# A change to a kernel

A Trainium2 kernel in raw Bass. Each change is traced through the code before it is run; then its result is given, and at the end why.

## The inputs

From the reference program:

~~~python
D_MODEL = 1024
BATCH = 1
SEQ = 512
DEPTH = 1
DEC_BATCH = 8
DEC_SEQ = 1
PAST_LEN = 2048
PAGE_SIZE = 128
N_META = 16
HA = 8
DK_A = 128
DV_A = 128
D_A = HA * DV_A
D_QKV_A = 3 * D_A
CONV_W = 4
CHUNK = 64
HB = 8
DH_B = 128
D_B = HB * DH_B
Q_BLOCK = 128
SB_SCALE = DH_B ** -0.5
D_FF = (((8 * D_MODEL + 2) // 3 + 255) // 256) * 256
D_IN = D_QKV_A + D_A + 2 * HA + 3 * D_B + 2 * D_MODEL
EPS = 1e-6
F32 = jnp.float32
kernel_name = 'hybrid_gdn_stickbreaking_decode_step'
_drawn_inputs = setup_inputs
def setup_inputs(seed: int = 0) -> dict:
    key = jax.random.key(seed)
    ks = jax.random.split(key, 24)
    n_pages = PAST_LEN // PAGE_SIZE
    n_phys = (DEC_BATCH * n_pages * 5 + 3) // 4
    def nrm(k, shape, s):
        return jax.random.normal(k, shape, F32) * s
    page_table = jax.random.permutation(ks[6], n_phys)[:DEC_BATCH * n_pages].reshape(
        DEC_BATCH, n_pages).astype(jnp.int32)
    return {
        'x_prompt': nrm(ks[0], (BATCH, SEQ, D_MODEL), 1.0),
        'x_sample': nrm(ks[1], (DEC_BATCH, DEC_SEQ, D_MODEL), 1.0),
        'cache_k': nrm(ks[2], (DEPTH, n_phys, PAGE_SIZE, HB, DH_B), 1.0),
        'cache_v': nrm(ks[3], (DEPTH, n_phys, PAGE_SIZE, HB, DH_B), 1.0),
        'state_rec': nrm(ks[4], (DEPTH, DEC_BATCH, HA, DK_A, DV_A), 0.1),
        'state_conv': nrm(ks[5], (DEPTH, DEC_BATCH, CONV_W - 1, D_QKV_A), 1.0),
        'page_table': page_table,
        'meta_tokens': nrm(ks[7], (N_META, D_MODEL), 1.0),
        'norm_mix': 1.0 + nrm(ks[8], (DEPTH, D_MODEL), 0.01),
        'w_in': nrm(ks[9], (DEPTH, D_MODEL, D_IN), D_MODEL ** -0.5),
        'conv_w': nrm(ks[10], (DEPTH, CONV_W, D_QKV_A), CONV_W ** -0.5),
        'a_log': jnp.log(jax.random.uniform(ks[11], (DEPTH, HA), F32, 1.0, 16.0)),
        'dt_bias': -4.0 + nrm(ks[12], (DEPTH, HA), 0.5),
        'gdn_norm': 1.0 + nrm(ks[13], (DEPTH, DV_A), 0.01),
        'sb_bias': -6.0 + nrm(ks[21], (DEPTH, HB), 0.5),
        'w_pa': nrm(ks[14], (DEPTH, D_A, D_MODEL), D_A ** -0.5),
        'w_pb': nrm(ks[15], (DEPTH, D_B, D_MODEL), D_B ** -0.5),
        'w_o': nrm(ks[16], (DEPTH, D_MODEL, D_MODEL), D_MODEL ** -0.5),
        'norm_ffn': 1.0 + nrm(ks[17], (DEPTH, D_MODEL), 0.01),
        'w_ffn_in': nrm(ks[18], (DEPTH, D_MODEL, 2 * D_FF), D_MODEL ** -0.5),
        'w_ffn_out': nrm(ks[19], (DEPTH, D_FF, D_MODEL), D_FF ** -0.5),
        'norm_final': 1.0 + nrm(ks[20], (D_MODEL,), 0.01),
    }
def setup_inputs(seed=0):
    import zlib
    import numpy as np
    out = dict(_drawn_inputs(seed))
    spreads = {}
    factors = {'norm_mix': 3.907, 'gdn_norm': 8.0, 'sb_bias': 8.0, 'norm_ffn': 8.0, 'norm_final': 5.915}
    for name, (base, spread) in spreads.items():
        noise = np.random.default_rng([zlib.crc32(name.encode()), seed]).standard_normal(out[name].shape)
        drawn = base * np.exp(spread * noise) if base else spread * noise
        out[name] = __import__('jax').numpy.asarray(drawn.astype(out[name].dtype))
    for name, factor in factors.items():
        out[name] = (out[name] * factor).astype(out[name].dtype)
    return out
~~~

## The kernel

This version passes the check below. Parts that the changes do not touch are left out, as marked.

~~~python
from contextlib import ExitStack
import concourse.bass as bass
from concourse import mybir
F32 = mybir.dt.float32
F32R = mybir.dt.float32r
I32 = mybir.dt.int32
ALU = mybir.AluOpType
ACT = mybir.ActivationFunctionType
AX = mybir.AxisListType
P = 128
D = 1024
KT = D // P
META, SEQ, DB = 16, 512, 8
LP = META + SEQ
TOKENS = LP + DB
HALF = TOKENS // 2
KEPT = TOKENS - META
TT = 5
LAST = TOKENS - 4 * P
LASTP = LP - 4 * P
H = 8
PAGES, PAGE = 16, 128
CW = 4
D_FF = 2816
FT = D_FF // P
SCALE = float(P) ** -0.5
EPS = 1e-6
NQKV = 24
SEGS = 9
RING = 4
CONSTS = 6
# ... lines 32 to 38 stand in the diff
    for name, col in SEG_W:
# ... lines 40 to 47 left out
T_AB, T_Q, T_SEG = 0, 1, 9
T_PB = T_SEG + SEGS * KT
T_O = T_PB + KT
# ... lines 51 to 58 stand in the diff
    return "act"
READ_COUNT = []
for _t in range(TILES):
    READ_COUNT.append(sum(reader(u) == reader(_t) for u in range(_t + 1)))
# ... lines 63 to 66 left out
def piece_of(t):
    return t if t < T_FO else T_FO + 3 * (t - T_FO)
# ... lines 69 to 83 left out
_n = 0
# ... lines 85 to 88 left out
for (_s, _q), _pages in K_PAGES.items():
# ... lines 90 to 92 left out
    elif _s != "att":
        _half, _t = (len(_pages) + 1) // 2, max(KT * 2, KT * _s + 2 * _q - 1)
        K_ISSUE[_t // KT, _t % KT] = K_ISSUE.get((_t // KT, _t % KT), []) + _pages[:_half]
        K_ISSUE[_s, 2 * _q] = K_ISSUE.get((_s, 2 * _q), []) + _pages[_half:]
CONV_ORDER = [*range(H, 2 * H), *range(0, H), *range(2 * H, 3 * H)]
INVERT_AT = {(4, 0): range(0, 9), (4, 1): range(9, 20), (4, 2): range(20, 31)}
# ... lines 99 to 121 stand in the diff
    return sum(quad_ring(m) == quad_ring(n) for m in range(n + 1))
def quad_before(n):
    return max((m for m in range(n) if quad_ring(m) == quad_ring(n)), default=None)
# ... lines 125 to 136 stand in the diff
def fr(v):
    return v.bitcast(F32R)
def build(nc, io):
    with ExitStack() as ctx:
# ... lines 141 to 146 left out
        def sem(name):
            return ctx.enter_context(nc.semaphore(name))
        ps = ctx.enter_context(nc.psum_tensor("ps", [P, 8, 512], F32))
        xn, xn2 = twins("xn", [P, KT, TOKENS])
        obT, obT2 = twins("obT", [P, H, TOKENS])
        wring, wring2 = twins("wring", [P, RING, KT * P])
        kring, kring2 = twins("kring", [P, RING, D])
        vring, vring2 = twins("vring", [P, RING, D])
        qv, qv2 = twins("qv", [P, 4, D])
        qbc, qbc2 = qv[:, 0:2, :], qv2[:, 0:2, :]
        vacc, vacc2 = qv[:, 2:4, :], qv2[:, 2:4, :]
        rows, rows2 = twins("rows", [P, D])
# ... lines 159 to 164 left out
        ident = sb("ident", [P, P])
# ... lines 166 to 169 left out
        lvl, lvl2 = twins("lvl", [P, 7, P])
        selv = sb("selv", [P, H])
        qdram = nc.dram_tensor("qdram", [DB, D], F32).ap()
        cols = sb("cols", [P, 32])
# ... lines 174 to 181 left out
        R, R2 = twins("R", [P, 21056])
        def at(o, *shape):
            n = 1
            for s in shape:
                n *= s
            v = R[:, o:o + n]
            if len(shape) == 2:
                v = v.rearrange("p (a b) -> p a b", a=shape[0])
            return v
        A8 = KT * TOKENS
# ... lines 192 to 209 left out
        cT = at(0, NQKV, TOKENS)
        oaT = at(0, H, TOKENS)
# ... lines 212 to 219 left out
        lsmall = lvl[:, 0:5, :].rearrange("p a n -> p (a n)")
# ... lines 221 to 226 left out
        Lm = {32: in_heads(kring, 2), 64: in_heads(kring, 3)}
        gm, QL, DC, O, osq = slot(6), slot(7), [in_heads(qbc, 0), slot(2)], in_heads(qbc, 1), slot(3)
        vnb, S = in_heads(vacc, 0), in_heads(vacc, 1)
        Tm = [in_heads(vring, 2), in_heads(vring, 0)]
# ... lines 231 to 237 stand in the diff
        xdram = [nc.dram_tensor(f"xdram{i}", [P, 1024], F32).ap() for i in range(2)]
        a4dram = nc.dram_tensor("a4dram", [H, 256], F32).ap()
# ... lines 240 to 270 stand in the diff
        onr = small[:, 10, :]
        srow = sb("srow", [1, P])
        dsm = sb("dsm", [P, 10, 64])
        krow, vrow = rows[64:P, 0:P], rows[64:P, P:2 * P]
# ... lines 275 to 289 left out
        w_used = sem("w_used")
        act_read = sem("act_read")
        dve_read = sem("dve_read")
# ... lines 293 to 298 left out
        va_c = sem("va_c")
# ... lines 300 to 302 left out
        v_sum, ob_s = sem("v_sum"), sem("ob_s")
        tok_t, tok_a, tok_d = sem("tok_t"), sem("tok_a"), sem("tok_d")
        k_out, v_out, c_out, r_out, y_out = [sem("k_out0"), sem("k_out1")], sem("v_out"), sem("c_out"), sem("r_out"), sem("y_out")
        s_s, s_z, s_abs, s_exp, s_ln, s_sp = (sem(n) for n in ("s_s", "s_z", "s_abs", "s_exp", "s_ln", "s_sp"))
        s_msp, s_c, s_arg, s_marg, s_w, s_av, s_o = (sem(n) for n in ("s_msp", "s_c", "s_arg", "s_marg", "s_w", "s_av", "s_o"))
# ... lines 308 to 322 left out
        t_in = [sem(f"t_in{i}") for i in range(4)]
# ... lines 324 to 330 stand in the diff
            return 16 * (n // RING + 1)
        pieces = weight_pieces()
        def done(t):
            return piece_of(t) + (3 if t >= T_FO else 1)
        def wait_read(eng, t):
            eng.wait_ge(act_read if reader(t) == "act" else dve_read, READ_COUNT[t])
        def w_load(sp, p):
            name, col, k0, k1, n = pieces[p]
            if p >= RING:
                sp.wait_ge(w_used, p - RING + 1)
            dst = wring[:, p % RING, :].rearrange("p (k n) -> p k n", k=KT)[:, 0:k1 - k0, 0:n]
            src = io[name][k0 * P:k1 * P, col:col + n].rearrange("(k p) n -> p k n", p=P)
            sp.dma_start(dst, src).then_inc(w_in_slot[p % RING], 16)
        def split_hi(act, t):
# ... lines 345 to 366 stand in the diff
            return ps[0:m, 2 * (t % 2):2 * (t % 2) + 2, 0:half_of(t)]
        def kept(v):
            return v[:, META:TOKENS]
        def halves(v):
            return v.rearrange("p (a b) -> p a b", a=2)
        def per_head(v, n):
            return v.unsqueeze(2).to_broadcast([v.shape[0], v.shape[1], n])
# ... lines 374 to 419 left out
        def _(sp):
# ... lines 421 to 447 left out
            def k_page(b, p):
# ... lines 449 to 452 left out
                sp.dma_start(kring[:, n % RING:n % RING + 1, :],
                             io["cache_k"][bass.ds(row, 1), :, :].rearrange("a p n -> p a n"))\
                  .then_inc(k_in[n % RING], 16)
                if p == 6 and b + 1 < DB:
                    spread_q(b + 1)
            def spread_q(b):
                if b >= 2:
                    sp.wait_ge(k_used, PAGES * (b - 1))
                sp.dma_start(qbc[:, b % 2, :], qdram[b:b + 1, :].to_broadcast([P, D])).then_inc(qb_in[b % 2], 16)
            def v_quad(n):
# ... lines 463 to 471 stand in the diff
                    sp.dma_start(ring[:, i:i + 1, :], io["cache_v"][bass.ds(row, 1), :, :].rearrange("a p n -> p a n"))\
# ... lines 473 to 539 left out
            for s in range(SEGS):
                for j in range(KT):
# ... lines 542 to 552 left out
                        decay_dma()
# ... lines 554 to 559 stand in the diff
                    for n in QUAD_ISSUE.get(t, ()):
# ... lines 561 to 572 left out
                if s == 1:
                    for i in range(2 * H):
                        for b, p in K_PAGES["att", i]:
# ... lines 576 to 581 stand in the diff
                    last_inverse()
                    get_inverse(3)
                if s == 4:
# ... lines 585 to 592 stand in the diff
            for t in range(TT):
                sp.wait_ge(tok_a, 2 * TT + t + 1)
                sp.wait_ge(tok_d, 2 * TT + t + 1)
                if t < 4:
                    sp.dma_start(io["y_prompt"][t * P:(t + 1) * P, :], ytok[:, t, :]).then_inc(y_out, 16)
                else:
                    sp.dma_start(io["y_sample"], ytok[0:DB, 4, :]).then_inc(y_out, 16)
# ... lines 600 to 606 left out
        def _(pe):
            mm, tr = nc.tensor.matmul, nc.tensor.transpose
# ... lines 609 to 630 left out
            def tile(t, src, ready=False):
                if t >= 2:
                    wait_read(pe, t - 2)
                m, k, n_k = pieces[piece_of(t)][4], 0, FT if t >= T_FO else KT
                a, n = first_token(t), half_of(t)
                for p in range(piece_of(t), done(t)):
                    pe.wait_ge(w_in_slot[p % RING], slot_value(p))
                    for kk in range(pieces[p][3] - pieces[p][2]):
                        if ready:
                            pe.wait_ge(xn_ready, kk + 1)
                        for i in range(2):
                            last = mm(ps[0:m, 2 * (t % 2) + i, 0:n], w_block(p, kk),
                                      src[:, k, a + i * n:a + i * n + n], start=(k == 0), stop=(k == n_k - 1))
                        k += 1
                    last.then_inc(w_used, 1)
            def tile_split(t, hi, lo, ready=None):
                if t >= 2:
                    wait_read(pe, t - 2)
# ... lines 649 to 663 stand in the diff
                    last.then_inc(w_used, 1)
            def cumulate(b):
# ... lines 666 to 671 left out
                mm(ps[:, 4, 0:P - H], ones[:, :], dsuf[:, 1, H:P], start=False, stop=True).then_inc(d_cum, 1)
# ... lines 673 to 687 left out
            def sum_v(b):
                pe.wait_ge(va_c, b - V_EARLY + 1)
                if b > V_EARLY:
                    pe.wait_ge(ob_s, b - V_EARLY)
# ... lines 692 to 698 stand in the diff
                    pe.wait_ge(tok_a, i - 1)
# ... lines 700 to 964 left out
            def sampled_step(j):
# ... lines 966 to 976 left out
                if j == 2:
                    pe.wait_ge(t_dve, T_VN + 1)
                    tr(ps[0:64, 4, P:2 * P], dsm[:, 3, :], ident[:, :])
                    tr(ps[0:64, 4, 2 * P:3 * P], dsm[:, 1, :], ident[:, :]).then_inc(t_pe, 1)
                    pe.wait_ge(t_dve, T_OSQ)
                    mm(ps[:, 5, 64:128], ones[:, :], dsm[:, 6, :], start=True, stop=True).then_inc(t_pe, 1)
                if j >= 4:
                    j -= 4
                    pe.wait_ge(t_act, 2)
                    pe.wait_ge(t_pool, j + 1)
                    pe.wait_ge(t_dve, T_ROWS)
                    for i in range(4):
# ... lines 989 to 996 stand in the diff
            transpose_x(0, xs0, xs0[:, 4, :])
            pe.wait_ge(par_in, 16 * 8)
            tr(ps[:, 6, 0:25], prow[0:25, :], ident[0:25, 0:25])
            tr(ps[:, 6, P:P + 96], crow[0:96, :], ident[0:96, 0:96]).then_inc(par_t, 1)
# ... lines 1001 to 1009 left out
            wait_read(pe, T_SEG - 1)
            pe.wait_ge(cb_c, 2)
            for h in range(H):
                m = tr(ps[0:DB, 6 + h // 4, (h % 4) * P:(h % 4) * P + P], qbT[:, h, LP:TOKENS], ident[:, :])
            m.then_inc(qr_t, 1)
# ... lines 1015 to 1032 stand in the diff
                        for n in QUAD_AT[s * KT + j]:
# ... lines 1034 to 1066 left out
                if s == 4:
                    wait_read(pe, T_SEG + 5 * KT - 2)
                    wait_read(pe, T_SEG + 5 * KT - 1)
# ... lines 1070 to 1077 stand in the diff
            pe.wait_ge(xt_a, 2 * KT)
# ... lines 1079 to 1084 left out
            pe.wait_ge(a_lo, 2 * KT + FT)
# ... lines 1086 to 1093 left out
        def _(act):
# ... lines 1095 to 1123 left out
            def weights(b):
                act.wait_ge(d_arg, b + 1)
# ... lines 1126 to 1137 stand in the diff
                nc.scalar.copy(dst[0:n, 0:512], ps[0:n, 2 * (i % 2), :]).then_inc(tok_a, 1)
# ... lines 1139 to 1226 left out
            def chunks():
# ... lines 1228 to 1250 left out
                for c in range(TT):
# ... lines 1252 to 1260 left out
                    for g in G2:
                        after("pe", c, "vn", g)
                        nc.scalar.copy(vnb[0:n, 4 * g:4 * g + 4, :], wide(4 + g, c, P)).then_inc(g_act, 1)
                    if c + 1 < TT:
                        decay_columns(c + 1)
                    after("dve", c, "ms")
# ... lines 1267 to 1272 stand in the diff
                           ps[:, 6 + g, 0:4 * n].rearrange("p (h j) -> p h j", h=4), ACT.Copy,
                           scale=cols[:, 24:25]).then_inc(g_act, 1)
# ... lines 1275 to 1279 left out
            def sampled_out():
                act.wait_ge(t_dve, T_ON)
# ... lines 1282 to 1295 left out
            for s in range(SEGS):
                for j in range(KT):
# ... lines 1298 to 1306 left out
                    elif s in (2, 3, 4):
# ... lines 1308 to 1345 left out
                            q_square(2 * n - 33)
# ... lines 1347 to 1363 stand in the diff
                if s == 1:
# ... lines 1365 to 1369 left out
                if s == 4:
# ... lines 1371 to 1378 stand in the diff
            copy_x(1, hT)
            def h_there(base):
                def wait(k):
                    act.wait_ge(dve_read, base + k + 1)
# ... lines 1383 to 1407 left out
        def _(dve):
# ... lines 1409 to 1414 left out
            def normalise(u, src, w0, rs):
                dve.wait_ge(sq_used, KT * (u + 1))
                a = META if u else 0
                rs = rs[:, a:TOKENS]
# ... lines 1419 to 1421 left out
                v.reciprocal(rs, rs).then_inc(rc_ready, 1)
# ... lines 1423 to 1429 stand in the diff
                if u == 1:
                    act_lo(dve, 2 * KT - 1, x_hi[KT - 1], x_full[KT - 1], x_lo[KT - 1])
            def k_page(b, p):
                n = b * PAGES + p
                dve.wait_ge(k_in[n % RING], slot_value(n))
# ... lines 1435 to 1450 left out
            def chain_sp(b):
                dve.wait_ge(d_ln, b + 1)
                if b >= 1:
                    dve.wait_ge(d_cum, b)
                v.scalar_tensor_tensor(dsp[:, :], dz[:, b % 4, :], 0.0, de[:, :], ALU.max, ALU.add)\
                    .then_inc(d_sp, 1)
                dve.wait_ge(d_sp, b + 1)
                src = dsp[:, :]
                for i, step in enumerate((H, 2 * H, 4 * H, 8 * H)):
                    dst = dsuf[:, i % 2, :]
                    v.tensor_copy(dst[:, P - step:P], src[:, P - step:P])
                    v.tensor_tensor(dst[:, 0:P - step], src[:, 0:P - step], src[:, step:P], ALU.add).then_inc(d_suf, 1)
                    dve.wait_ge(d_suf, 4 * b + i + 1)
                    src = dst
            def chain_arg(b):
                dve.wait_ge(d_cum, b + 1)
                v.tensor_tensor(dz[:, b % 4, :], dz[:, b % 4, :], ps[:, 4, 0:P], ALU.subtract).then_inc(d_arg, 1)
# ... lines 1468 to 1600 left out
            def chunks():
# ... lines 1602 to 1653 left out
                for c in range(TT):
# ... lines 1655 to 1699 left out
                    v.tensor_tensor(O[0:n, :, :], O[0:n, :, :], per_head(onr[0:n, 2 * H:3 * H], P), ALU.mult)\
# ... lines 1701 to 1706 stand in the diff
                    ins.then_inc(t_dve, 1)
                    count[0] += 1
                    dve.wait_ge(t_dve, count[0])
                def bh(x):
                    return x.rearrange("p (b h) -> p b h", h=H)
# ... lines 1712 to 1719 stand in the diff
                step(v.tensor_tensor(bh(t1), of(2), bh(t1), ALU.subtract))
                step(v.tensor_tensor(vn, t1, be, ALU.mult))
                step(v.tensor_tensor(t2, sqk[:, :, 0], eg, ALU.mult))
# ... lines 1723 to 1735 stand in the diff
                            r = 16 * j + 4 * i + r4
                            m = v.scalar_tensor_tensor(st[:, r, :], st[:, r, :], eg[:, r:r + 1],
                                                       ps[:, 4 + i % 2, r4 * P:r4 * P + P], ALU.mult, ALU.add)
                        m.then_inc(t_dve, 1)
# ... lines 1740 to 1756 left out
            v.memset(R[:, 2 * A8:2 * A8 + P], 0.0).then_inc(kpad, 1)
            dve.wait_ge(qr_t, 1)
# ... lines 1759 to 1765 stand in the diff
# ... lines 1766 to 1769 left out
                for q in range(4):
# ... lines 1771 to 1777 left out
# ... lines 1778 to 1792 stand in the diff
# ... lines 1793 to 1806 left out
                if s == 4:
# ... lines 1808 to 1810 left out
                    for i in range(6):
                        dve.wait_ge(co_t, i + 1)
# ... lines 1813 to 1825 stand in the diff
                    split_lo(dve, T_O)
            act_lo(dve, KT - 1, m_hi[KT - 1], m_full[KT - 1], m_lo[KT - 1])
            split_lo(dve, T_O + 1)
# ... lines 1829 to 1838 left out
            for n in range(FT + 1):
                if n < FT:
                    split_lo(dve, T_FI + 2 * n + 2)
                    if n < FT - 1:
                        split_lo(dve, T_FI + 2 * n + 3)
                if n >= 1:
                    act_lo(dve, 2 * KT + n - 1, h_hi[n - 1], h_full[n - 1], h_lo[n - 1])
# ... lines 1846 to 1852 stand in the diff
                dve.wait_ge(w_used, done(T_FO + n))
                v.tensor_tensor(halves(kept(hT[:, n, :])), halves(kept(hT[:, n, :])), pair(T_FO + n), ALU.add)\
                    .then_inc(dve_read, 1)
                if n + 2 < KT:
                    split_lo(dve, T_FO + n + 2)
            dve.wait_ge(dve_read, READ_COUNT[T_FO + KT - 1])
# ... lines 1859 to 1862 left out
        def _(pool):
            g_ = nc.gpsimd
# ... lines 1865 to 1986 left out
            for c in range(TT):
# ... lines 1988 to 2000 left out
                g_.tensor_tensor(osq[0:n, :, :], O[0:n, :, :], O[0:n, :, :], ALU.mult).then_inc(g_pool, 1)
# ... lines 2002 to 2004 left out
            def masked_rows(j):
# ... lines 2006 to 2023 stand in the diff
AB_X, AB_G, AB_B, AB_END, AB_DEND = 4, 6, 5, 10, 6
N_ROWS, N_END = 3, 13
T_VN, T_OSQ, T_ROWS, T_ON, T_S0 = 5, 9, 11, 13, 13
# ... lines 2027 to 2039 left out
def kernel(**inputs):
# ... lines 2041 to 2045 left out
    for name, shape in _VIEWS.items():
        a = _np.ascontiguousarray(inputs[name]).reshape(shape)
        arrays[f"in_{name}"] = a
        io[name] = nc.dram_tensor(f"in_{name}", shape, mybir.dt.from_np(a.dtype), kind="ExternalInput").ap()
    io["state_conv3"] = io["state_conv"].rearrange("(b i) n -> b i n", i=3)
    for name, shape, _ in _OUTS:
        io[name] = nc.dram_tensor(f"out_{name}", shape, F32, kind="ExternalOutput").ap()
# ... lines 2053 to 2055 left out
~~~

## The check

Each version is built for the chip and then run in the instruction-level simulator with its race detector on. The run must end, and the outputs must be finite and agree with the reference within bounds. A version can fail by a data race, a semaphore race, a deadlock, NaN or inf, wrong values, a read of memory that it has not written, or a refusal by the build. The simulator fills memory that was never written with NaN and refuses most reads of bytes that still belong to an earlier tile.

## Change 1, to the kernel above

~~~diff
--- before.py
+++ after.py
@@ -32,7 +32,7 @@
 NEG = -1.0e30
 C_QKV, C_Z, C_AB, C_Q, C_K, C_V, C_GA, C_GB = 0, 3072, 4096, 4112, 5136, 6160, 7184, 8208
 SEG_W = [("w_in", C_K), ("w_in", C_V), ("w_in", C_QKV + D), ("w_in", C_QKV), ("w_in", C_QKV + 2 * D),
-         ("w_in", C_Z), ("w_in", C_GA), ("w_pa", 0), ("w_in", C_GB)]
+         ("w_in", C_Z), ("w_in", C_GA), ("w_in", C_GB), ("w_pa", 0)]
 def weight_pieces():
     out = [("w_in", C_AB, 0, KT, 2 * H)]
     out += [("w_in", C_Q + P * n, 0, KT, P) for n in range(KT)]
@@ -51,8 +51,9 @@
 T_FI = T_O + KT
 T_FO = T_FI + 2 * FT
 TILES = T_FO + KT
+FIRST_SPLIT = T_SEG + 5 * KT
 def reader(t):
-    if T_SEG + 7 * KT <= t < T_SEG + 8 * KT or T_PB <= t < T_FI or t >= T_FO:
+    if T_SEG + 8 * KT <= t < T_FI or t >= T_FO:
         return "dve"
     if T_FI <= t < T_FO:
         return "act" if (t - T_FI) % 2 == 0 else "dve"
@@ -99,23 +100,23 @@
 KN_SS = {**{h: h + 1 for h in range(H)}, H: H + 1}
 def conv_at(u):
     return T_SEG + 2 * KT + u
-SOFT_AT = {(0, 5): 0, (1, 4): 1, (2, 0): 2, (2, 3): 3, (2, 7): 4, (6, 0): 5, (6, 4): 6, (8, 0): 7}
-SUMS_AT = {(0, 6): 0, (1, 5): 1, (2, 0): 2, (2, 5): 3, (3, 1): 4, (6, 0): 5, (6, 5): 6, (8, 0): 7}
-WEIGHT_AT = {(1, 1): 0, (1, 7): 1, (2, 1): 2, (2, 7): 3, (3, 3): 4, (6, 1): 5, (6, 6): 6, (8, 1): 7}
-SP_AT = {(0, 3): 0, (1, 2): 1, (2, 0): 2, (2, 2): 3, (3, 0): 4, (6, 0): 5, (6, 2): 6, (8, 0): 7}
-ARG_AT = {(1, 0): 0, (1, 3): 1, (2, 0): 2, (2, 3): 3, (3, 1): 4, (6, 0): 5, (6, 2): 6, (8, 0): 7}
+SOFT_AT = {(0, 5): 0, (1, 4): 1, (2, 0): 2, (2, 3): 3, (2, 7): 4, (6, 0): 5, (6, 4): 6, (7, 2): 7}
+SUMS_AT = {(0, 6): 0, (1, 5): 1, (2, 0): 2, (2, 5): 3, (3, 1): 4, (6, 0): 5, (6, 4): 6, (7, 2): 7}
+WEIGHT_AT = {(1, 1): 0, (1, 7): 1, (2, 1): 2, (2, 7): 3, (3, 3): 4, (6, 2): 5, (6, 6): 6, (7, 4): 7}
+SP_AT = {(0, 3): 0, (1, 2): 1, (2, 0): 2, (2, 2): 3, (3, 0): 4}
+SP_TILE = {(6, 0): 5, (6, 4): 6, (7, 2): 7}
+ARG_AT = {(1, 0): 0, (1, 3): 1, (2, 0): 2, (2, 3): 3, (3, 1): 4}
+ARG_TILE = {(6, 1): 5, (6, 5): 6, (7, 3): 7}
 QUADS = 4
 V_EARLY = 0
-QUAD_TILES = [8 * 5 + 2, 8 * 5 + 4, 8 * 5 + 6]
-QUAD_TILES += sorted([*range(8 * 6, 8 * 8 + 7), *range(8 * 6 + 2, 8 * 8 + 7, 4)])
+QUAD_TILES = [41, 42, 43, 44, 44, 45, 45, 46, 46, 47] + [i for i in range(8 * 6, 8 * 8 + 7) if i != 8 * 7 + 3]
 QUAD_AT = {}
 for _n, _t in enumerate(QUAD_TILES):
     QUAD_AT.setdefault(_t, []).append(_n)
 N_HALF = 2 * V_EARLY * QUADS
 N_QUAD = (DB - V_EARLY) * QUADS
-FIRST_LATE = 3
 def quad_ring(n):
-    return 1 if n < FIRST_LATE else (n - FIRST_LATE) % 2
+    return n % 2
 def quad_of(n):
     return V_EARLY + n // QUADS, n % QUADS
 def quad_use(n):
@@ -125,12 +126,7 @@
 QUAD_ISSUE = {}
 for _n in range(N_QUAD):
     _m = quad_before(_n)
-    if _n == 0:
-        _t = 8 * 5
-    elif _n == FIRST_LATE:
-        _t = 8 * 6
-    else:
-        _t = QUAD_TILES[_m] + 1
+    _t = 8 * 5 if _m is None else QUAD_TILES[_m] + 1
     QUAD_ISSUE.setdefault(max(_t, max(QUAD_ISSUE, default=0)), []).append(_n)
 LAST_QUAD = {QUAD_TILES[n]: quad_of(n)[0] for n in range(QUADS - 1, N_QUAD, QUADS)}
 SUM_V_AT = {t + 1: b for t, b in LAST_QUAD.items()}
@@ -231,7 +227,7 @@
         Um = [in_heads(vring, 3), in_heads(vring, 1)]
         U4 = lsmall[:, 0:P].rearrange("p (h j) -> p h j", h=H)
         vflat = vring[:, 2:4, :].rearrange("p a n -> p (a n)")
-        ztmp = vflat[:, 0:2 * TOKENS].rearrange("p (a t) -> p a t", a=2)
+        ztmp = vacc[:, 1, :].rearrange("p (a t) -> p a t", a=2)
         vhalf = qv[:, 2:4, :].rearrange("p a n -> p (a n)")[:, SB_ALL:SB_ALL + 512]
         qsq = [vacc[:, :, :].rearrange("p a n -> p (a n)")[:, LP * i:LP * i + LP] for i in range(3)]
         adram = nc.dram_tensor("adram", [P, 1024], F32).ap()
@@ -240,31 +236,41 @@
         x4dram = nc.dram_tensor("x4dram", [H, 256], F32).ap()
         cvt = vacc[:, 1, 64:64 + NQKV * DB].rearrange("p (n b) -> p n b", b=DB)
         st = at(G0, 64, P)
-        ksel = vring[64:P, 0:2, :].rearrange("p a (r j) -> p (a r) j", r=8)
-        sgA = at(A8, KT, TOKENS)
-        sgB = at(2 * A8, KT, TOKENS)
-        mT = at(3 * A8, KT, TOKENS)
-        hT = at(0, KT, TOKENS)
-        xs1, xs1_end = at(A8, TT - 1, D), at(4 * A8 + 2 * TOKENS, D)
-        hid = at(A8, FT, TOKENS)
-        gtmp = at(A8 + FT * TOKENS, 2, TOKENS)
+        def masked_keys(a):
+            return cT[64:P, 2 * H + a, 0:512].rearrange("p (r j) -> p r j", r=4)
+        obdram = nc.dram_tensor("obdram", [P, H, 512], F32).ap()
+        obR = at(A8, H, TOKENS)
+        sgA = at(2 * A8, KT, TOKENS)
+        sgB = at(3 * A8, KT, TOKENS)
+        mT = sgA
+        hT = at(A8, KT, TOKENS)
+        xs1, xs1_end = at(0, TT - 1, D), at(4 * A8 + 2 * TOKENS, D)
+        gtmp = at(0, 2, TOKENS)
         sq1 = at(3 * A8 + TT * D, 2, TOKENS)
         rstd1 = at(3 * A8 + TT * D + 2 * TOKENS, TOKENS)
-        ytok = at(A8, TT, D)
-        whi, wlo = vring2, wring2
+        ytok = at(2 * A8, TT, D)
+        def w_high(p, n):
+            return qbc2[:, p % 2, 0:n] if p < T_O else vring2[:, p % RING, 0:n]
+        wlo = wring2
         def flat(buf):
             return buf[:, :, :].rearrange("p a n -> p (a n)")
         def cut(buf, n, o=0):
             return [buf[:, o + i * TOKENS:o + (i + 1) * TOKENS] for i in range(n)]
         def low_parts(ob, r, k, q, va, lv, ro):
-            return (cut(r, KT, 3 * A8), cut(flat(ob), KT),
-                    cut(flat(k), 7) + cut(r, 7, A8 + (FT + 2) * TOKENS) + cut(flat(q), 3) + cut(flat(va), 3)
-                    + cut(flat(lv), 1) + cut(ro, 1))
-        m_full, x_full, h_full = low_parts(obT, R, kring, qbc, vacc, lvl, rows)
-        m_lo, x_lo, h_lo = low_parts(obT2, R2, kring2, qbc2, vacc2, lvl2, rows2)
-        m_hi = cut(flat(kring2), 7) + cut(flat(qbc2), 1)
-        x_hi = cut(flat(xn2), KT)
-        h_hi = cut(R2, FT, A8)
+            return (cut(r, KT, 2 * A8), cut(flat(ob), KT),
+                    cut(flat(k), 7) + cut(r, 6, 2 * TOKENS) + cut(r, 1, 2 * A8 + FT * TOKENS) + cut(flat(q), 3)
+                    + cut(flat(va), 3) + cut(flat(lv), 1) + cut(ro, 1))
+        def kept_all(views):
+            return [v[:, META:TOKENS] for v in views]
+        m_full, x_full, h_full = (kept_all(v) for v in low_parts(obT, R, kring, qbc, vacc, lvl, rows))
+        m_lo, x_lo, h_lo = (kept_all(v) for v in low_parts(obT2, R2, kring2, qbc2, vacc2, lvl2, rows2))
+        m_hi = kept_all(cut(flat(kring2), 7) + cut(flat(qbc2), 1))
+        x_hi = kept_all(cut(flat(xn2), KT))
+        h_hi = kept_all(cut(R2, FT, 2 * A8))
+        n_full, n_hi, n_lo = (kept_all(cut(flat(b), KT)) for b in (xn, obT2, xn2))
+        oa_full, oa_lo = kept_all(cut(R, KT)), kept_all(cut(R2, KT))
+        oa_hi = [R2[:, 4 * A8 + KEPT * i:4 * A8 + KEPT * i + KEPT] for i in range(7)] + [flat(lvl2)[:, 0:KEPT]]
+        ob_full, ob_hi, ob_lo = kept_all(cut(R, KT, A8)), kept_all(cut(flat(obT2), KT)), kept_all(cut(R2, KT, A8))
         sq2, rstd2 = obT[:, 0:2, :], obT[:, 2, :]
         small = sb("small", [P, 11, 40])
         gt, bt, gP, eG, eR, eL, nbG, tmp1, tmp2, eal = (small[:, i, :] for i in range(10))
@@ -324,7 +330,8 @@
         t_pe, t_dve, t_act, t_pool = (sem(n) for n in ("t_pe", "t_dve", "t_act", "t_pool"))
         z_done, zs_done = sem("z_done"), sem("zs_done")
         zs_cp = sem("zs_cp")
-        zsv = vflat[:, 2 * D - H * DB:2 * D].rearrange("p (h b) -> p h b", h=H)
+        zsv = lsmall[:, 560:560 + H * DB].rearrange("p (h b) -> p h b", h=H)
+        g_hi, g_lo, ob_out, ob_in = sem("g_hi"), sem("g_lo"), sem("ob_out"), sem("ob_in")
         w_hi, w_lo = sem("w_hi"), sem("w_lo")
         a_full, a_hi, a_lo = sem("a_full"), sem("a_hi"), sem("a_lo")
         def slot_value(n):
@@ -345,22 +352,31 @@
             for p in range(piece_of(t), done(t)):
                 n = (pieces[p][3] - pieces[p][2]) * P
                 act.wait_ge(w_in_slot[p % RING], slot_value(p))
-                nc.scalar.activation(fr(whi[:, p % RING, 0:n]), wring[:, p % RING, 0:n], ACT.Copy).then_inc(w_hi, 1)
+                if FIRST_SPLIT + 2 <= p < T_O:
+                    act.wait_ge(w_used, p - 1)
+                nc.scalar.activation(fr(w_high(p, n)), wring[:, p % RING, 0:n], ACT.Copy).then_inc(w_hi, 1)
         def split_lo(dve, t):
             for p in range(piece_of(t), done(t)):
                 n = (pieces[p][3] - pieces[p][2]) * P
-                dve.wait_ge(w_hi, p - piece_of(T_O) + 1)
-                nc.vector.tensor_tensor(fr(wlo[:, p % RING, 0:n]), wring[:, p % RING, 0:n], whi[:, p % RING, 0:n],
+                dve.wait_ge(w_hi, p - FIRST_SPLIT + 1)
+                nc.vector.tensor_tensor(fr(wlo[:, p % RING, 0:n]), wring[:, p % RING, 0:n], w_high(p, n),
                                         ALU.subtract).then_inc(w_lo, 1)
         def act_hi(act, i, dst, src):
             if i < 2 * KT:
                 act.wait_ge(a_full, i + 1)
             else:
                 act.wait_ge(dve_read, READ_COUNT[T_FI + 2 * (i - 2 * KT) + 1])
-            nc.scalar.activation(fr(kept(dst)), kept(src), ACT.Copy).then_inc(a_hi, 1)
+            nc.scalar.activation(fr(dst), src, ACT.Copy).then_inc(a_hi, 1)
         def act_lo(dve, i, hi, full, lo):
             dve.wait_ge(a_hi, i + 1)
-            nc.vector.tensor_tensor(fr(kept(lo)), kept(full), kept(hi), ALU.subtract).then_inc(a_lo, 1)
+            nc.vector.tensor_tensor(fr(lo), full, hi, ALU.subtract).then_inc(a_lo, 1)
+        def gate_hi(dst, src):
+            nc.scalar.activation(fr(dst), src, ACT.Copy).then_inc(g_hi, 1)
+        def gate_lo(dve, i, hi, full, lo):
+            dve.wait_ge(g_hi, i + 1)
+            nc.vector.tensor_tensor(fr(lo), full, hi, ALU.subtract).then_inc(g_lo, 1)
+        def sampled_columns(views):
+            return [v[:, KEPT - DB:KEPT] for v in views]
         def w_block(p, k):
             return wring[:, p % RING, :].rearrange("p (k n) -> p k n", k=KT)[:, k, 0:pieces[p][4]]
         def pair(t, m=P):
@@ -463,9 +479,6 @@
                 b, g = quad_of(n)
                 if quad_before(n) is not None:
                     sp.wait_ge(v_used, quad_before(n) + 1)
-                if n == FIRST_LATE:
-                    sp.wait_ge(zs_done, 1)
-                    sp.wait_ge(t_dve, T_S0 + 16)
                 ring = (vring, kring)[quad_ring(n)]
                 for i in range(4):
                     row = page_row(b, 4 * g + i)
@@ -554,6 +567,7 @@
                     if s == 6 and j == 0:
                         for i in range(4):
                             store_states(i)
+                        sp.dma_start(obR[:, :, META:LP], obdram[:, :, :]).then_inc(ob_in, 16)
                     if s < 2:
                         for b, p in K_ISSUE[s, j]:
                             k_page(b, p)
@@ -576,6 +590,9 @@
                             k_page(b, p)
                         if i == 0:
                             store_kv()
+                if s == 1:
+                    sp.wait_ge(s_o, H)
+                    sp.dma_start(obdram[:, :, :], obT[:, :, META:LP]).then_inc(ob_out, 16)
                 if s == 4:
                     get_inverse(1)
                     get_inverse(2)
@@ -585,8 +602,7 @@
                     gdn_dma()
             for p in range(T_SEG + SEGS * KT + 3, T_O):
                 w_load(sp, p)
-            sp.wait_ge(r_out, 16 * 5)
-            wait_read(sp, T_SEG + 8 * KT - 1)
+            sp.wait_ge(w_used, done(T_SEG + 9 * KT - 1))
             load_x_again()
             for p in range(T_O, len(pieces)):
                 w_load(sp, p)
@@ -649,15 +665,14 @@
                 k, n_k = 0, FT if t >= T_FO else KT
                 n = half_of(t)
                 for p in range(piece_of(t), done(t)):
-                    pe.wait_ge(w_lo, p - piece_of(T_O) + 1)
+                    pe.wait_ge(w_lo, p - FIRST_SPLIT + 1)
                     for kk in range(pieces[p][3] - pieces[p][2]):
-                        w_h, w_l = (b[:, p % RING, kk * P:kk * P + P] for b in (whi, wlo))
+                        w_h, w_l = w_high(p, KT * P)[:, kk * P:kk * P + P], wlo[:, p % RING, kk * P:kk * P + P]
                         if ready is not None:
                             pe.wait_ge(a_lo, ready + k + 1)
                         for w, x in ((w_h, hi), (w_h, lo), (w_l, hi)):
                             for i in range(2):
-                                last = mm(ps[:, 2 * (t % 2) + i, 0:n], fr(w),
-                                          fr(x[k][:, META + i * n:META + i * n + n]),
+                                last = mm(ps[:, 2 * (t % 2) + i, 0:n], fr(w), fr(x[k][:, i * n:i * n + n]),
                                           start=(k == 0 and w is w_h and x is hi),
                                           stop=(k == n_k - 1 and w is w_l))
                         k += 1
@@ -692,7 +707,7 @@
                 else:
                     pe.wait_ge(selv_ready, 4)
                 for h in range(H):
-                    m = mm(ps[:, 5, h:h + 1], vacc[:, b % 2, h * P:h * P + P], selv[:, h:h + 1], start=True, stop=True)
+                    m = mm(ps[:, 5, h:h + 1], vacc[:, 0, h * P:h * P + P], selv[:, h:h + 1], start=True, stop=True)
                 m.then_inc(v_sum, 1)
             def to_tokens(i, src, t):
                 if i >= 2:
@@ -989,8 +1004,7 @@
                         if 4 * j + i >= 2:
                             pe.wait_ge(t_dve, T_S0 + 4 * j + i - 1)
                         for r4 in range(4):
-                            r = 4 * i + r4
-                            m = mm(ps[:, 4 + i % 2, r4 * P:r4 * P + P], ksel[:, r, :], vrow[:, :],
+                            m = mm(ps[:, 4 + i % 2, r4 * P:r4 * P + P], masked_keys(i)[:, r4, :], vrow[:, :],
                                    start=True, stop=True)
                         m.then_inc(t_pe, 1)
             pe.wait_ge(const_ready, CONSTS)
@@ -1015,18 +1029,27 @@
             pe.wait_ge(qr_c, 1)
             decay_rows()
             for s in range(SEGS):
-                src = oaT if s == 7 else xn
-                if s == 7:
-                    pe.wait_ge(z_done, KT)
-                    pe.wait_ge(zs_done, 1)
+                if s == 5:
+                    pe.wait_ge(g_lo, KT)
+                if s == 8:
+                    pe.wait_ge(g_lo, 2 * KT)
                 if s == 6:
                     pe.wait_ge(t_dve, T_S0 + 16)
                 for j in range(KT):
-                    tile(T_SEG + s * KT + j, src)
+                    if s < 5:
+                        tile(T_SEG + s * KT + j, xn)
+                    elif s < 8:
+                        tile_split(T_SEG + s * KT + j, n_hi, n_lo)
+                    else:
+                        tile_split(T_SEG + s * KT + j, oa_hi, oa_lo)
+                    if s * KT + j in SUM_V_AT:
+                        if s == 5:
+                            pe.wait_ge(t_dve, T_S0 + 4 * (j - 4))
+                        sum_v(SUM_V_AT[s * KT + j])
+                        if s == 5:
+                            pe.wait_ge(ob_s, SUM_V_AT[s * KT + j] - V_EARLY + 1)
                     if s == 5:
                         sampled_step(j)
-                    if s * KT + j in SUM_V_AT:
-                        sum_v(SUM_V_AT[s * KT + j])
                     if (s, j) in SUMS_AT:
                         cumulate(SUMS_AT[s, j])
                     if s * KT + j in QUAD_AT:
@@ -1070,8 +1093,9 @@
                     chunks()
                     conv_rows()
             pe.wait_ge(ob_s, DB - V_EARLY)
+            pe.wait_ge(g_lo, 3 * KT + 1)
             for n in range(KT):
-                tile(T_PB + n, obT)
+                tile_split(T_PB + n, ob_hi, ob_lo)
             wait_read(pe, T_PB + 6)
             wait_read(pe, T_PB + 7)
             transpose_x(1, xs1, xs1_end)
@@ -1126,12 +1150,12 @@
                 go(dw[:, b, :], dz[:, b % 4, :], ACT.Exp).then_inc(d_w, 1)
             def put_v(b):
                 act.wait_ge(v_used, QUADS * (b - V_EARLY + 1))
-                if b >= V_EARLY + 2:
-                    act.wait_ge(v_sum, b - V_EARLY - 1)
-                nc.scalar.copy(vacc[:, b % 2, :].rearrange("p (a n) -> p a n", a=2), ps[:, 6:8, :]).then_inc(va_c, 1)
+                if b > V_EARLY:
+                    act.wait_ge(v_sum, b - V_EARLY)
+                nc.scalar.copy(vacc[:, 0, :].rearrange("p (a n) -> p a n", a=2), ps[:, 6:8, :]).then_inc(va_c, 1)
             def put_o(b):
                 act.wait_ge(v_sum, b - V_EARLY + 1)
-                nc.scalar.copy(obT[:, :, LP + b], ps[:, 5, 0:H]).then_inc(ob_s, 1)
+                nc.scalar.copy(obR[:, :, LP + b], ps[:, 5, 0:H]).then_inc(ob_s, 1)
             def token_bank(i, dst, t):
                 act.wait_ge(tok_t, i + 1)
                 n = kept_rows(t) if i >= 2 * TT else rows_of(t)
@@ -1267,6 +1291,11 @@
                     go(onr[0:n, H:2 * H], onr[0:n, 0:H], ACT.Sqrt, bias=epsc[0:n, :]).then_inc(g_act, 1)
                     if c + 1 < TT:
                         levels(c + 1)
+                    if 1 <= c <= 3:
+                        if c == 1:
+                            act.wait_ge(ob_out, 16)
+                        for k in range(3 * c - 3, min(3 * c, KT)):
+                            gate_hi(n_hi[k], n_full[k])
                     for g in G2:
                         after("pe", c, "ot", g)
                         go(oaT[:, 4 * g:4 * g + 4, t0:t0 + n],
@@ -1347,17 +1376,38 @@
                         if n == 22:
                             q_rows()
                     elif s == 5:
+                        if j == 0:
+                            act.wait_ge(r_out, 16)
                         if j >= 2:
                             act.wait_ge(z_done, j - 1)
+                        split_hi(act, t + 1)
+                        if t - T_SEG in SUM_V_AT:
+                            put_o(SUM_V_AT[t - T_SEG])
                         act.wait_ge(w_used, done(t))
-                        go(halves(kept(ztmp[:, j % 2, :])), pair(t), ACT.Silu).then_inc(act_read, 1)
-                    elif s in (6, 8):
+                        b = 2 * (t % 2)
+                        go(ztmp[:, j % 2, 0:260], ps[:, b, 0:260], ACT.Silu)
+                        go(ztmp[:, j % 2, 260:512], ps[:, b + 1, 0:252], ACT.Silu)
+                        go(zsv[:, j, :], ps[:, b + 1, 252:260], ACT.Silu).then_inc(act_read, 1)
+                    elif s in (6, 7):
+                        split_hi(act, t + 1)
                         read_tile(t, (sgA if s == 6 else sgB)[:, j, :], ACT.Sigmoid)
+                        if s == 6:
+                            if j == 0:
+                                act.wait_ge(zs_done, 1)
+                                act.wait_ge(z_done, KT)
+                                act.wait_ge(r_out, 16 * 5)
+                            gate_hi(oa_hi[j], oa_full[j])
+                    elif s == 8:
+                        split_hi(act, t + 1)
+                        if j == 0:
+                            act.wait_ge(w_used, done(T_SEG + 8 * KT - 1))
+                            act.wait_ge(ob_in, 16)
+                        gate_hi(ob_hi[j][:, 0:512], ob_full[j][:, 0:512])
                     if s == 5 and j == 3:
                         sampled_root()
                     if s == 5 and j == 5:
                         sampled_out()
-                    if s * KT + j in SUM_V_AT:
+                    if s != 5 and s * KT + j in SUM_V_AT:
                         put_o(SUM_V_AT[s * KT + j])
                     if s * KT + j in LAST_QUAD:
                         put_v(LAST_QUAD[s * KT + j])
@@ -1371,8 +1421,13 @@
                     silu_conv(NQKV - 2)
                     silu_conv(NQKV - 1)
                     chunks()
+                    split_hi(act, FIRST_SPLIT)
             act.wait_ge(v_used, N_QUAD)
+            act.wait_ge(ob_s, DB - V_EARLY)
+            nc.scalar.activation(fr(obT2[:, :, LP:TOKENS]), obR[:, :, LP:TOKENS], ACT.Copy).then_inc(g_hi, 1)
             for n in range(KT):
+                if n + 1 < KT:
+                    split_hi(act, T_PB + n + 1)
                 act_hi(act, n, m_hi[n], m_full[n])
                 if n in (5, 6):
                     split_hi(act, T_O + n - 5)
@@ -1423,7 +1478,7 @@
                 dve.wait_ge(rc_ready, u + 1)
                 for k in range(KT):
                     dst, full = (x_full[k], a_full) if u == 1 else (xn[:, k, :], xn_ready)
-                    v.scalar_tensor_tensor(dst[:, a:TOKENS], src[:, k, a:TOKENS], cols[:, w0 + k:w0 + k + 1], rs,
+                    v.scalar_tensor_tensor(dst if u == 1 else dst[:, a:TOKENS], src[:, k, a:TOKENS], cols[:, w0 + k:w0 + k + 1], rs,
                                            ALU.mult, ALU.mult).then_inc(full, 1)
                     if u == 1 and k >= 1:
                         act_lo(dve, KT + k - 1, x_hi[k - 1], x_full[k - 1], x_lo[k - 1])
@@ -1701,6 +1756,11 @@
                         .then_inc(g_dve, 1)
                     if c + 1 < TT:
                         levels(c + 1)
+                    if 1 <= c <= 3:
+                        if c == 1:
+                            dve.wait_ge(w_used, done(T_SEG + 5 * KT - 1))
+                        for k in range(3 * c - 3, min(3 * c, KT)):
+                            gate_lo(dve, k, n_hi[k], n_full[k], n_lo[k])
             def sampled_delta():
                 count = [0]
                 def step(ins):
@@ -1712,8 +1772,12 @@
                 def of(i):
                     return cT[:, H * i:H * i + H, LP:TOKENS].rearrange("p h b -> p b h")
                 qk, kk, t1, vn, t2, o, osq, rs, eg, be = (dsm[:, i, :] for i in range(10))
+                z = FIRST_SPLIT
+                split_lo(dve, z)
                 step(v.tensor_tensor(bh(qk), of(0), of(1), ALU.mult))
                 step(v.tensor_copy(bh(kk), of(1)))
+                split_lo(dve, z + 1)
+                split_lo(dve, z + 2)
                 dve.wait_ge(t_pe, 2)
                 sqk = ps[:, 4, 0:P].rearrange("p (r two) -> p r two", two=2)
                 step(v.tensor_tensor(t1, sqk[:, :, 1], eg, ALU.mult))
@@ -1723,13 +1787,16 @@
                 step(v.tensor_tensor(o, vn, ps[:, 5, 0:64], ALU.mult))
                 step(v.tensor_tensor(o, o, t2, ALU.add))
                 step(v.tensor_tensor(osq, o, o, ALU.mult))
+                split_lo(dve, z + 3)
                 dve.wait_ge(t_pe, 3)
                 step(v.tensor_copy(vrow[:, :], ps[0:64, 4, P:2 * P]))
                 step(v.tensor_copy(krow[:, :], ps[0:64, 4, 2 * P:3 * P]))
+                split_lo(dve, z + 4)
                 dve.wait_ge(t_act, 2)
                 step(v.reciprocal(rs, rs))
                 step(v.tensor_tensor(o, o, rs, ALU.mult))
                 for j in range(4):
+                    split_lo(dve, z + 5 + j)
                     for i in range(4):
                         dve.wait_ge(t_pe, 5 + 4 * j + i)
                         for r4 in range(4):
@@ -1759,7 +1826,7 @@
             v.tensor_copy(qrow[:, :].rearrange("p (a n) -> p a n", a=2), ps[0:DB, 6:8, :]).then_inc(qr_c, 1)
             decays()
             log_decays()
-            for s in range(SEGS):
+            for s in range(5):
                 if s == 1:
                     dve.wait_ge(ab_a, 8)
                     v.scalar_tensor_tensor(nbG, bt, -1.0, eG, ALU.mult, ALU.mult).then_inc(n_bg, 1)
@@ -1778,15 +1845,6 @@
                     if s in (2, 3, 4) and (s - 2) * KT + 2 * q >= 2:
                         conv((s - 2) * KT + 2 * q - 2)
                         conv((s - 2) * KT + 2 * q - 1)
-                    if s == 7:
-                        for j in (2 * q, 2 * q + 1):
-                            dve.wait_ge(act_read, READ_COUNT[T_SEG + 6 * KT + j])
-                            dve.wait_ge(w_used, done(T_SEG + s * KT + j))
-                            v.tensor_tensor(halves(kept(mT[:, j, :])), halves(kept(sgA[:, j, :])), pair(T_SEG + s * KT + j), ALU.mult)\
-                                .then_inc(dve_read, 1)
-                        continue
-                    if s == 5:
-                        continue
                     for b, p in K_PAGES.get((s, q), []):
                         k_page(b, p)
                     if (s, q) == (3, 3):
@@ -1813,13 +1871,34 @@
                         v.tensor_copy(convrow_sb[0:11, i, :], ps[0:11, (0, 1, 2, 3, 6, 7)[i], :])\
                             .then_inc(co_c, 1)
                     sampled_delta()
+            for s in (6, 7, 8):
+                for j in range(KT):
+                    t = T_SEG + s * KT + j
+                    split_lo(dve, t + 1)
+                    if (s, j) in SP_TILE:
+                        chain_sp(SP_TILE[s, j])
+                    if (s, j) in ARG_TILE:
+                        chain_arg(ARG_TILE[s, j])
+                    if s == 6:
+                        gate_lo(dve, KT + j, oa_hi[j], oa_full[j], oa_lo[j])
+                    if s == 8:
+                        gate_lo(dve, 2 * KT + j, ob_hi[j][:, 0:512], ob_full[j][:, 0:512], ob_lo[j][:, 0:512])
+                        dve.wait_ge(act_read, READ_COUNT[T_SEG + 6 * KT + j])
+                        dve.wait_ge(w_used, done(t))
+                        v.tensor_tensor(halves(kept(sgA[:, j, :])), halves(kept(sgA[:, j, :])), pair(t), ALU.mult)\
+                            .then_inc(dve_read, 1)
+            dve.wait_ge(g_hi, 3 * KT + 1)
+            nc.vector.tensor_tensor(fr(R2[:, A8:2 * A8].rearrange("p (h t) -> p h t", h=H)[:, :, LP:TOKENS]), obR[:, :, LP:TOKENS], obT2[:, :, LP:TOKENS], ALU.subtract)\
+                .then_inc(g_lo, 1)
             for n in range(KT):
-                dve.wait_ge(act_read, READ_COUNT[T_SEG + 8 * KT + n])
+                if n + 1 < KT:
+                    split_lo(dve, T_PB + n + 1)
+                dve.wait_ge(act_read, READ_COUNT[T_SEG + 7 * KT + n])
                 dve.wait_ge(w_used, done(T_PB + n))
                 v.tensor_tensor(halves(kept(sgB[:, n, :])), halves(kept(sgB[:, n, :])), pair(T_PB + n), ALU.mult)\
                     .then_inc(dve_read, 1)
                 dve.wait_ge(dve_read, READ_COUNT[T_PB + n])
-                v.tensor_tensor(kept(mT[:, n, :]), kept(mT[:, n, :]), kept(sgB[:, n, :]), ALU.add).then_inc(a_full, 1)
+                v.tensor_tensor(m_full[n], m_full[n], kept(sgB[:, n, :]), ALU.add).then_inc(a_full, 1)
                 if n >= 1:
                     act_lo(dve, n - 1, m_hi[n - 1], m_full[n - 1], m_lo[n - 1])
                 if n == KT - 1:
@@ -1846,7 +1925,7 @@
                 if n < FT:
                     dve.wait_ge(act_read, READ_COUNT[T_FI + 2 * n])
                     dve.wait_ge(w_used, done(T_FI + 2 * n + 1))
-                    v.tensor_tensor(halves(kept(h_full[n])), halves(kept(gtmp[:, n % 2, :])), pair(T_FI + 2 * n + 1), ALU.mult)\
+                    v.tensor_tensor(halves(h_full[n]), halves(kept(gtmp[:, n % 2, :])), pair(T_FI + 2 * n + 1), ALU.mult)\
                         .then_inc(dve_read, 1)
             split_lo(dve, T_FO + 1)
             for n in range(KT):
@@ -2006,18 +2085,19 @@
                 pool.wait_ge(t_dve, T_ROWS)
                 if j:
                     pool.wait_ge(t_pe, 4 + 4 * j)
-                g_.tensor_tensor(ksel[:, :, :], krow[:, :].unsqueeze(1).to_broadcast([64, 16, P]),
-                                 per_head(ident[64:P, 64 + 16 * j:64 + 16 * j + 16], P), ALU.mult).then_inc(t_pool, 1)
+                for a in range(4):
+                    o = 64 + 16 * j + 4 * a
+                    m = g_.tensor_tensor(masked_keys(a), krow[:, :].unsqueeze(1).to_broadcast([64, 4, P]),
+                                         per_head(ident[64:P, o:o + 4], P), ALU.mult)
+                m.then_inc(t_pool, 1)
             for j in range(KT):
                 pool.wait_ge(act_read, READ_COUNT[T_SEG + 5 * KT + j])
-                g_.tensor_copy(zsv[:, j, :], ztmp[:, j % 2, LP:TOKENS]).then_inc(zs_cp, 1)
-                g_.tensor_tensor(oaT[:, j, META:LP], oaT[:, j, META:LP], ztmp[:, j % 2, META:LP], ALU.mult).then_inc(z_done, 1)
+                g_.tensor_tensor(oaT[:, j, META:LP], oaT[:, j, META:LP], ztmp[:, j % 2, :], ALU.mult).then_inc(z_done, 1)
                 if 3 <= j < 7:
                     pool.wait_ge(z_done, j + 1)
                     masked_rows(j - 3)
                     pool.wait_ge(t_pool, j - 2)
             pool.wait_ge(t_act, 3)
-            pool.wait_ge(zs_cp, KT)
             g_.tensor_tensor(oaT[:, :, LP:TOKENS], oaT[:, :, LP:TOKENS], zsv[:, :, :], ALU.mult).then_inc(zs_done, 1)
 NPHYS = 160
 NCONST = 12
~~~

### Trace

1. Hunks, in the diff's order.
- SEG_W swaps C_GB and w_pa; FIRST_SPLIT is new; `reader` moves "dve" to segment 8.
- The AT tables, QUAD_TILES, `quad_ring` and QUAD_ISSUE change the attention tail's schedule and the vring/kring use.
- `ztmp` moves to vacc[:,1,:]; `ksel` becomes `masked_keys` in cT; obdram and obR are new; sgA, sgB, mT, hT, ytok and the hi/lo views move.
- `w_high` puts the high weights of p < T_O in qbc2[:, p % 2]. zsv moves to lsmall. Semaphores g_hi, g_lo, ob_out and ob_in are new.
- `split_hi` gains a w_used wait; `split_lo` and the PE count w_hi and w_lo from FIRST_SPLIT. gate_hi and gate_lo are new.
- SP loses the zs_done wait, gains the obT to obdram to obR trip, and gates the x reload on w_used.
- PE uses tile_split for segments 5 to 8 and for T_PB, with new sum_v waits in segment 5.
- ACT issues `split_hi(act, t + 1)` from segment 5, plus gate_hi, put_o moves, and T_PB splits in the last loop. DVE gets the matching split_lo, gate_lo and multiplies. Pool builds masked keys in four parts.

2. Numbers. T_SEG = 9, SEGS = 9 and KT = 8, so T_PB = 81, T_O = 89 and FIRST_SPLIT = 49. Below T_FO, `piece_of(t)` is t, so one piece belongs to each tile.

3. QUAD_TILES. The first list has 10 entries; range(48, 71) has 23 less tile 59, so 22; the total is 32 = N_QUAD. LAST_QUAD gives n=3 at tile 44 and n=7 at tile 46, so sum_v falls at tiles 45 and 47. Counts agree.

4. Does the sum_v in segment 5 deadlock? At j=5 PE waits `T_S0 + 4 * (j - 4)` = 17. sampled_step(4) fed four DVE steps, which take t_dve from 13 to 17. Those DVE steps come before `split_lo(dve, z + 6)` and need nothing later from PE. At j=7 the wait is 25, fed by steps 4 to 6. PE then waits ob_s >= 1; ACT's put_o at tile 45 stands before its `act.wait_ge(w_used, done(t))`, and needs only v_sum. No cycle there, and PSUM bank 5 is ordered by the same waits.

5. Is the two-slot high buffer safe? For p >= 51 ACT waits `w_used, p - 1`, meaning pieces 0 to p-2 were consumed, and p-2 is the previous holder of qbc2[:, p % 2]. Piece 49 overwrites O (slot 1) after ACT's chunk 4 waits on "ot" of both groups, so the transposes have read O. DC[0] lies under piece 50; its chunk lines are left out. The slot reuse itself holds.

6. ztmp now overlays S. ACT waits `r_out, 16` at j=0 before the first Silu write, and z_done j-1 for each reuse of the two rows. Pool's z_done increment is on the multiply that reads ztmp. Closed as far as printed. The waits SP makes before the first vring quad at tile 40, now that the zs_done wait is gone, are in left-out lines.

7. Do w_hi counts match pieces? `split_lo` does `dve.wait_ge(w_hi, p - FIRST_SPLIT + 1)`, which is right only if ACT splits pieces in ascending order from 49. First trips: ACT splits 49 after chunks, then 50 to 81 through `split_hi(act, t + 1)` in segments 5 to 8. DVE goes z to z+4, z+5+j up to 57, then 58 to 81. In order so far: piece 81 is increment 33 and its wait is 81 - 49 + 1 = 33.

8. Last loop on ACT, for n in range(KT):
- `if n + 1 < KT: split_hi(act, T_PB + n + 1)`, then act_hi, then `if n in (5, 6): split_hi(act, T_O + n - 5)`.
- n=0 to 4 split pieces 82 to 86, increments 34 to 38.
- n=5 splits 87 (increment 39), then T_O = 89 (increment 40).
- n=6 splits 88 (increment 41), then 90 (increment 42).
Piece 89 is split before piece 88.

9. DVE at n=6 runs `split_lo(dve, T_PB + n + 1)` with piece 88. It waits w_hi >= 88 - 49 + 1 = 40, and increment 40 is the one for piece 89. DVE then reads w_high(88) = qbc2[:, 0] and writes wlo slot 88 % 4 = 0. ACT's activation for piece 88, with increment 41, writes qbc2[:, 0] and reads wring[:, 0].

10. Does anything else order the two? Before that point DVE at n=5 waits `w_used` 87, and its `act_lo(dve, 4, ...)` waits a_hi >= 5. Neither follows ACT's split of 88, which stands after act_hi(5). In split_lo there is no w_in_slot wait either. On the ACT side, the split of 88 waits w_used >= 87 and its load; nothing makes it precede or follow the DVE read. The overview page of the Trainium skill states that engines run in parallel and synchronise only through semaphores, so ACT's write to qbc2[:, 0] and DVE's read of it are unordered. So are DVE's in-place write of the ring slot (`wlo = wring2`, the twin of wring) and ACT's read of it.

11. Can a deadlock come before this? Piece 89's load needs w_used >= 86 and the SP gate of 81, both met by PE without piece 88. PE's tile 88 waits w_lo >= 40, which DVE supplies after the early wait. So the loop is reached and runs on. The later waits realign: piece 89 needs 41 and piece 90 needs 42.

12. Remaining places. gate_lo counts: 8 from chunks, 8 from segment 6, 8 from segment 8, then one for the sampled columns, 25, matching PE's `3 * KT + 1`. masked_keys uses partitions 64 to 127, as does vrow, and its reuse waits t_pe. These close on printed lines.

13. Weighing. The order inversion of pieces 88 and 89 is fixed by the program text, so on every schedule the wait of 40 is met by the wrong piece's increment. If the read goes first it uses piece 86's high part, and wrong values would follow, but the detector should report the unordered access first. The shared increments come from one in-order engine, so a report of a data race over qbc2 or wring is likelier than a semaphore race. The forecast is a data race between ACT and DVE near the end of the T_PB loop.

Verdict before the run: it fails with a data race (chance of passing: 4 in 100).

### Result

The version failed with a data race.

~~~text
RaceCondition: Single-core race (core 0)
READ(qv_split) without proper synchronization with prior op WRITE(qv_split) which is Activation instruction #486, but this READ is only synchronized with Activation instructions through #485.
Prior Instruction I-14130 : ACT Activation wait:S[w_used]>=87 out=[dt.float32r@qv_split_set:[[4096, 128], [1, 1024]]] in=[dt.float32@wring_set:[[4096, 128], [1, 1024]], 0, 1, 0] func=ActivationFunctionType.Copy  update:S[w_hi]++1
Current Instruction I-16982 : DVE TensorTensor wait:S[w_hi]>=40 out=[dt.float32r@wring_split_set:[[4096, 128], [1, 1024]]] in=[dt.float32@wring_set:[[4096, 128], [1, 1024]], dt.float32@qv_split_set:[[4096, 128], [1, 1024]]] op=AluOpType.subtract  update:S[w_lo]++1
~~~

## Trying a fix

Steps 8 and 9 of the trace found this fault. The reader is DVE's `split_lo` for piece 88, waiting `w_hi` >= 40; the writer is ACT's split of 88, update 41, which waits `w_used` >= 87. A repair must put ACT's split of 88 before that of 89.

~~~diff
--- before.py
+++ after.py
@@ -1430,6 +1430,6 @@
                     split_hi(act, T_PB + n + 1)
                 act_hi(act, n, m_hi[n], m_full[n])
-                if n in (5, 6):
-                    split_hi(act, T_O + n - 5)
+                if n in (6, 7):
+                    split_hi(act, T_O + n - 6)
             copy_x(1, hT)
             def h_there(base):
~~~

ACT now splits 88 and 89 at n=6 and 90 at n=7, so the increments are 40, 41 and 42, as DVE's waits assume. Each split stands before anything DVE or PE needs from it, so no cycle appears. Writing `m_hi[7]` over `qbc2` waits `a_full` 8, behind `w_used` 89. The risk is a later fault in the moved R views, which the race stopped the run from reaching; passing stays the likelier outcome. Chance of passing: 77 in 100.

The patched version passed the check.

The run confirms the order 88, 89, 90, and with it that the moved R views and the overwrite of `qbc2` by `m_hi[7]` pass in the simulator; the patched version was not run on a chip. The patch cures the fault and keeps all of the change. The new order is not the only repair, as the "must" above suggests: with the old order, a wait of 41 for piece 88 would also have followed its split. It gives up only the earlier place of the splits of 89 and 90, each now one trip later.

## Why change 1 failed

A count on a shared semaphore names a piece only while the producer issues the pieces in the order that the consumer's arithmetic assumes. The rule comes from the code's own counting in `split_lo`. Before the change this ACT loop split only T_O and T_O + 1, in ascending order, and the DVE counted from `piece_of(T_O)`. The overview page of the Trainium skill says that engines synchronise only through semaphores, so a chip could also subtract the old contents of `qbc2` slot 0; not run.

The trace in hindsight. Steps 8 and 9 decided it, and both hold: the split order 87, 89, 88, 90 and the wait of 40. Recounted, `FIRST_SPLIT = 49`, increments 39 to 42, 32 quads, t_dve 17 and 25, and g_lo 25 all hold.

The run names only the qv_split pair; the wring pair of step 10 is unnamed, and the new order removes it too. Step 13's choice of a data race over a semaphore race was a judgement that the result settles. Step 6 rested partly on left-out SP lines and step 5 left DC open; the pass of the patched version shows only that the simulator accepts them.

To carry over. When a wait computes its count from an item's index, list the producer's issue order through every interleaved loop trip, especially where a change adds items ahead of calls already placed at fixed trips.
